# A change to a kernel

A Trainium2 kernel in raw Bass. Each change is traced through the code before it is run; then its result is given, and at the end why.

## The inputs

From the reference program:

~~~python
D_MODEL = 1024
BATCH = 1
SEQ = 256
DEPTH = 2
N_Q_HEADS = 8
N_KV_HEADS = 2
HEAD_DIM = 64
Q_GROUP = N_Q_HEADS // N_KV_HEADS
WINDOW = 128
BLOCK = 128
ROPE_THETA = 500000.0
ROT_DIM = HEAD_DIM // 4
ATTN_WIDTH = N_Q_HEADS * HEAD_DIM
KV_WIDTH = N_KV_HEADS * HEAD_DIM
NEG_INF = -1e30
CONV_WIDTH = D_MODEL // 2
CONV_K = 3
SSM_WIDTH = D_MODEL // 2
SSM_GROUP = 16
SSM_GROUPS = SSM_WIDTH // SSM_GROUP
SSM_STATE = 64
DT_MIN = 1e-3
DT_MAX = 1e-1
N_BRANCH = 3
GATE_WIDTH = N_BRANCH * D_MODEL
FFN_HIDDEN = -(-8 * D_MODEL // (3 * 256)) * 256
NORM_EPS = 1e-6
IN_SIZES = (ATTN_WIDTH, KV_WIDTH, KV_WIDTH, CONV_WIDTH, CONV_WIDTH, CONV_WIDTH, SSM_WIDTH, GATE_WIDTH)
IN_COLS = sum(IN_SIZES)
IN_SPLITS = tuple(int(v) for v in np.cumsum(IN_SIZES)[:-1])
EPS = 1e-6
CHUNK = 128
RET_HEADS = 4
RET_DK = 256
RET_DV = 512
RET_QK = RET_HEADS * RET_DK
RET_V = RET_HEADS * RET_DV
ROPE_BASE = 10000.0
SSD_INNER = 2 * D_MODEL
SSD_HEADDIM = 64
SSD_GROUPS = 4
SSD_STATE = 128
def setup_inputs(seed=0):
    out = dict(first_inputs(seed))
    for name, value in second_inputs(seed + 1).items():
        if name != "x":
            out[name + "_2"] = value
    return out
def setup_inputs(seed=0):
    import zlib
    import numpy as np
    out = dict(_drawn_inputs(seed))
    spreads = {}
    factors = {'b_gate': 5.222,
     'attn_sinks': 2.931,
     'ssm_a_re': 8.0,
     'ssm_b_re': 3.067,
     'ssm_b_im': 3.123,
     'ssm_c_re': 3.103,
     'ssm_c_im': 3.126,
     'conv_b_2': 2.879,
     'd_skip_2': 5.741,
     'ssd_norm_w_2': 3.835,
     'norm_ffn_w_2': 2.796,
     'final_norm_w_2': 2.89}
    for name, (base, spread) in spreads.items():
        noise = np.random.default_rng([zlib.crc32(name.encode()), seed]).standard_normal(out[name].shape)
        drawn = base * np.exp(spread * noise) if base else spread * noise
        out[name] = __import__('jax').numpy.asarray(drawn.astype(out[name].dtype))
    for name, factor in factors.items():
        out[name] = (out[name] * factor).astype(out[name].dtype)
    return out
~~~

## The kernel

This version passes the check below. Parts that the changes do not touch are left out, as marked.

~~~python
from contextlib import ExitStack
import concourse.bass as bass
from concourse import mybir
ALU = mybir.AluOpType
ACT = mybir.ActivationFunctionType
AX_X = mybir.AxisListType.X
F32 = mybir.dt.float32
F32R = mybir.dt.float32r
BF16 = mybir.dt.bfloat16
P = 128
T = 256
D = 1024
KD = D // P
DEPTH = 2
# ... lines 15 to 24 left out
SCORE_BANKS = 0, 1, 2
ROPE_BANKS = 2, 3, 0
N1 = 512 // P
STEP = 4
# ... lines 29 to 40 left out
Z_ORDER = 0, 1, 2, 3, 8, 9, 10, 11, 4, 5, 6, 7, 12, 13, 14, 15
RH = 4
SH, SP_, SG = 32, 64, 4
NI = 16
XB = 24
TRI = 3 * P
# ... lines 47 to 64 left out
for _name, _n in (("ones_d", P), ("ones_i", P), ("ident", P), ("g_mid", KD), ("g_final", KD),
                  ("rope_c", T), ("rope_s", T), ("rope_r", P), ("mask", TRI)):
# ... lines 67 to 71 left out
for _name, _n in (("cos", T), ("sin", T), ("tri", TRI)):
# ... lines 73 to 85 left out
ORDER1 = (
    {
# ... lines 88 to 111 left out
        31: (("scores", 0), ("mask", 0), ("scan",)),
        33: (("scores", 1), ("scores", 2)),
        34: (("mask", 1),),
        35: (("mask", 2), ("scores", 3), ("mask", 3), ("scores", 4)),
        36: (("mask", 4), ("turn",), ("scores", 5)),
        38: (("scores", 6), ("scores", 7), ("mask", 5)),
        39: (("mask", 6), ("mask", 7)),
# ... lines 119 to 130 left out
    {
# ... lines 132 to 152 left out
        32: (("mask", 0), ("mask", 1), ("mask", 2)),
        33: (("scores", 3), ("mask", 3), ("scores", 4)),
        34: (("out_power", 1), ("mask", 4)),
        36: (("out_power", 2), ("scores", 5), ("scores", 6), ("mask", 5)),
        37: (("out_power", 3), ("mask", 6), ("scores", 7), ("mask", 7), ("maxima",)),
# ... lines 158 to 166 left out
            ("pv_copy", 2)),
        50: (("pv_lo", 3), ("pv", 6), ("pv", 7), ("pv_copy", 3)),
    },
)
def tasks1(n):
    return [t for i in range(FI0) for t in (("slab", i),) + ORDER1[n].get(i, ())]
ORDER2 = {
    1: (("rows",),),
    3: (("cb", 0),),
# ... lines 176 to 216 stand in the diff
    after = {0: ("mean",), 1: ("roots",), 2: ("tok",), 3: ("h", 0), 4: ("h", 1), 5: ("h", 2), 6: ("h", 3), 7: ("lows",),
             8: ("plain",), 9: ("moved",), 10: ("dt",), 11: ("dt_copy",), 12: ("dt_rows",), 13: ("softplus",)}
    out = []
    for i in range(X20):
        out.append(("slab", i))
        if i in after:
            out.append(after[i])
        if i == 4:
            out.append(("values", 0))
# ... lines 226 to 237 left out
    for b in range(NI):
# ... lines 239 to 252 left out
def hybrid_kernel(nc, weights, x_t, p_d, c1_d, c2_d, decay_d, out_t):
    with ExitStack() as ctx:
# ... lines 255 to 287 left out
        pick = place("pick", [P, SH])
# ... lines 289 to 294 left out
        def in_arena(name, at, shape, dtype=F32, lead=0):
# ... lines 296 to 308 left out
        prob = in_arena("prob", 34816, [P, HEADS, TRI])
# ... lines 310 to 315 left out
        probt = in_arena("probt", 88064, [P, 2, TRI])
# ... lines 317 to 353 left out
        xs = in_arena("xs", 45056, [P, NI, T])
# ... lines 355 to 357 left out
        s_hi = in_arena("s_hi", 61472, [P, NI, T], F32R, lead=4)
        yr = in_arena("yr", 77824, [P, NI, T])
        s_lo = in_arena("s_lo", 77888, [P, NI, T], F32R, lead=4)
        zq = in_arena("zq", 32896, [P, T])
        lseg3 = in_arena("lseg3", 94208, [P, 2, TRI])
        masks = (lseg[:, 0, :, :], lseg[:, 1, :, :], lseg3[:, :, :])
# ... lines 364 to 373 left out
        rr = in_arena("rr", 103424, [P, 4, T])
        sg = in_arena("sg", 107520, [P, 2, T])
        pr = in_arena("pr", 109568, [P, 2, T])
        dts = place("dts", [P, 12, 2, SH], at=norm_at)
# ... lines 378 to 385 left out
        def par2(name, a=0, b=None):
            lo, hi = P2[name]
            return p2[:, lo + a:hi if b is None else lo + b]
# ... lines 389 to 393 left out
        mid = [ctx.enter_context(nc.psum_tensor(f"mid{i}", [P, 512], F32)) for i in range(4)]
        def sem(name):
            return ctx.enter_context(nc.semaphore(name))
# ... lines 397 to 497 left out
        a_log2 = sem("a_log2")
        a_root2 = sem("a_root2")
        v_qk = sem("v_qk")
        a_dt = sem("a_dt")
        v_dt = sem("v_dt")
        pe_dt = sem("pe_dt")
        pe_xt = sem("pe_xt")
        v_xdt = sem("v_xdt")
        pe_cb = sem("pe_cb")
# ... lines 507 to 513 stand in the diff
        v_ys = sem("v_ys")
        v_flo = sem("v_flo")
        v_gr = sem("v_gr")
        a_rhi = sem("a_rhi")
        v_pr = sem("v_pr")
        a_shi = sem("a_shi")
        a_zlog = sem("a_zlog")
        a_zroot = sem("a_zroot")
        v_z = sem("v_z")
        p_zsq = sem("p_zsq")
# ... lines 524 to 528 left out
        v_slo = sem("v_slo")
        v_mlo2 = sem("v_mlo2")
        block = ctx.enter_context(nc.Block())
        class Layer:
            def __init__(self, second, n):
# ... lines 534 to 537 left out
                self.norm = 2 * self.split
# ... lines 539 to 544 left out
        class Final:
            split = 2 * DEPTH
            norm = 4 * DEPTH
        def ffn_layout(second):
            return (FI_S2, FI_T2, FO_S2, FO_T2) if second else (FI0, FI0, FO_S1, FO_T1)
        class Later:
            def __init__(self, at, it, slabs, tiles, ffn=0):
                self.n, self.norm, self.split, self.it = at.n, at.norm, at.split, it
# ... lines 553 to 591 left out
        def _(pool):
            nc.gpsimd.memset(zpad[:, :], 0.0).then_inc(pad_ok, 1)
            def square(at, b):
# ... lines 595 to 597 left out
                nc.gpsimd.tensor_tensor(sqz[:, b % 4, :], xs[:, b, :], xs[:, b, :], ALU.mult).then_inc(p_zsq, 1)
# ... lines 599 to 612 left out
            pool.wait_ge(v_norm, Final.norm * 3 + 3)
# ... lines 614 to 616 left out
        def _(pe):
            mm = nc.tensor.matmul
            def mean(at, which):
                pe.wait_ge(sum_ok, at.norm + which + 1)
                mm(mid[0][:, 0:T], con1("ones_d"), work[:, 2, :], start=True, stop=True).then_inc(mean_ok, 1)
            def last_mean(part):
                if part == 0:
                    pe.wait_ge(sum_ok, Final.norm + 1)
                    mm(mid[0][:, 0:T], con1("ones_d"), work[:, 2, :], start=True, stop=False)
                else:
                    pe.wait_ge(sq_ok, Final.norm * KD + KD)
# ... lines 628 to 808 left out
            def s5_out(at):
# ... lines 810 to 813 left out
                for blk in range(N1):
                    for j in range(STEP):
                        for q in range(4):
                            pair = blk * 4 + q
# ... lines 818 to 1012 left out
            def ssd_values(at, b):
# ... lines 1014 to 1016 left out
                dst, mask = mid[2 + b % 2], masks[b % 3]
# ... lines 1018 to 1098 left out
        def _(act):
            def split(at, i):
# ... lines 1101 to 1103 left out
                nc.scalar.copy(w_hi[:, slot, :], w_raw[:, slot, :]).then_inc(hi_done, 1)
# ... lines 1105 to 1110 left out
            def gained(at, second, b):
                gain = (par2 if second else par1)("g_ffn", b, b + 1)
                wait_x(act, at, second, 1, b)
                nc.scalar.activation(g_hi[:, b, :], x[:, b, :], ACT.Identity, scale=gain).then_inc(gain_hi, 1)
            def ln_exp():
                nc.scalar.preload_act_table_set("natural_log_exp_and_others")
            def roots_of(at, which):
                act.wait_ge(mean_ok, at.norm + (which + 1))
                nc.scalar.activation(root[:, :], mid[0][:, 0:T], ACT.Ln, bias=EPS).then_inc(log_ok, 1)
                act.wait_ge(log_ok, at.norm + (which + 1))
                nc.scalar.activation(rinv[:, :], root[:, :], ACT.Exp, scale=-0.5).then_inc(root_ok, 1)
            def middle_roots(at):
                act.wait_ge(v_m2, 2)
                nc.scalar.activation(root[:, :], m2[:, :], ACT.Ln).then_inc(log_ok, 1)
                act.wait_ge(log_ok, at.norm + 1)
                nc.scalar.activation(rinv[:, :], root[:, :], ACT.Exp, scale=-0.5).then_inc(root_ok, 1)
            def plain_roots():
                act.wait_ge(meanb_ok, 1)
                nc.scalar.activation(root[:, :], mid[0][:, 0:T], ACT.Ln, bias=EPS).then_inc(logb_ok, 1)
                act.wait_ge(logb_ok, 1)
                nc.scalar.activation(r1[:, :], root[:, :], ACT.Exp, scale=-0.5).then_inc(rootb_ok, 1)
            def cast_h(at, j):
                act.wait_ge(hf_ok, at.split * 4 + (j + 1))
                nc.scalar.copy(h_hi[:, 2 * j:2 * j + 2, :], work[:, 2 * j:2 * j + 2, :]).then_inc(hhi_ok, 1)
            def raw(gain, b):
                nc.scalar.activation(g_hi[:, b, :], x[:, b, :], ACT.Identity, scale=gain[:, b:b + 1]).then_inc(start_hi, 1)
            def residual(at, second, b):
# ... lines 1138 to 1142 left out
                if at.split + 1 == 2 * DEPTH:
                    nc.scalar.activation(xg[:, b, :], x[:, b, :], ACT.Identity, scale=con1("g_final")[:, b:b + 1]).then_inc(xg_ok, 1)
                if at.split + 1 == DEPTH:
                    nc.scalar.activation(sqm[:, b, :], x[:, b, :], ACT.Square, scale=con1("g_mid")[:, b:b + 1]).then_inc(sqm_ok, 1)
            def ffn(at, second):
# ... lines 1148 to 1155 left out
                def pair(now, first):
# ... lines 1157 to 1188 left out
            def prep(at):
                nc.scalar.activation(tiny[:, 0, :], par1("log_dt"), ACT.Exp).then_inc(a_prep, 1)
            def prep_c(at):
                act.wait_ge(v_prep, at.n * 3 + 1)
                nc.scalar.activation(tiny[:, 2, :], tiny[:, 1, :], ACT.Exp).then_inc(a_prep, 1)
                act.wait_ge(v_prep, at.n * 3 + 2)
                nc.scalar.activation(tiny[:, 26, :], tiny[:, 5, :], ACT.Sin).then_inc(a_prep, 1)
                nc.scalar.activation(tiny[:, 27, :], tiny[:, 6, :], ACT.Sin, bias=HALF_PI).then_inc(a_prep, 1)
# ... lines 1197 to 1209 left out
            def turned_copy(at, g):
                part, first = g // 4, 4 * (g % 4)
                act.wait_ge(pe_tr, at.n * 8 + (g + 1))
                nc.scalar.copy(bt[:, part, first:first + 4, :].rearrange("p a s -> p (a s)"), mid[g % 4][:, :]).then_inc(a_bt, 1)
            def lag_copy(at, j):
                act.wait_ge(v_lag, at.n + 1)
                for i in range(j + 1):
                    row = STEP - 1 - (j - i)
# ... lines 1218 to 1228 left out
            def gelu(at):
                nc.scalar.preload_act_table(ACT.Gelu_apprx_tanh)
                for blk in range(N1):
                    act.wait_ge(v_yb, at.n * N1 + (blk + 1))
                    nc.scalar.activation(ysg[:, blk, :].rearrange("p (k j) -> p k j", j=STEP),
                                         u[:, blk, :, :].rearrange("p j k -> p k j"), ACT.Gelu_apprx_tanh).then_inc(a_gelu, 1)
                    act.wait_ge(a_gelu, at.n * N1 + (blk + 1))
                    nc.scalar.copy(ys_hi[:, blk, :], ysg[:, blk, :]).then_inc(a_yshi, 1)
                nc.scalar.preload_act_table(ACT.Sigmoid)
            def probs(at, h):
# ... lines 1239 to 1241 left out
                nc.scalar.copy(probt[:, h % 2, :], mid[1 + h % 2][:, 0:TRI]).then_inc(a_pt, 1)
            def attended(at, a):
                act.wait_ge(pe_pv, at.n * 8 + (2 * a + 2))
                nc.scalar.copy(o_hi[:, a, :], mid[0][:, 0:T]).then_inc(a_ohi, 1)
            def glu_high(at, n):
                act.wait_ge(v_yv, at.n * 2 + (n + 1))
                nc.scalar.copy(yv_hi[:, 2 * n:2 * n + 2, :], yv[:, 2 * n:2 * n + 2, :]).then_inc(a_yvhi, 1)
            def mixed_high(at, n):
                act.wait_ge(v_mg, at.n * 4 + (n + 1))
                nc.scalar.copy(h_hi[:, 2 * n:2 * n + 2, :], work[:, 2 * n:2 * n + 2, :]).then_inc(a_mhi, 1)
            def first_slab(at, i):
# ... lines 1253 to 1264 left out
                elif i < G0:
# ... lines 1266 to 1270 left out
                    if part == 2:
                        wait_out(act, at, i)
                        nc.scalar.copy(cv_hi[:, b, :], cy[:, b % 2, :]).then_inc(a_chi, 1)
# ... lines 1274 to 1294 left out
            for b in range(KD // 2):
                nc.scalar.activation(xd[:, b, :], x[:, b, :], ACT.Identity, scale=gain1[:, b:b + 1]).then_inc(a_xd, 1)
            prep_c(start)
            ln_exp()
            def cast_x(j):
# ... lines 1300 to 1303 left out
                nc.scalar.copy(g_hi[:, 2 * j:2 * j + 2, :], xd[:, 2 * j:2 * j + 2, :]).then_inc(start_hi, 2)
# ... lines 1305 to 1317 left out
            for n in range(DEPTH):
                at = Layer(False, n)
                for task in tasks1(n):
# ... lines 1321 to 1334 left out
                    elif task[0] == "vt_copy":
                        act.wait_ge(pe_v, n + 1)
                        nc.scalar.copy(vrow[:, :, :], mid[1][:, 0:T]).then_inc(a_v, 1)
# ... lines 1338 to 1346 left out
            def values(at, c):
# ... lines 1348 to 1350 left out
                for r in range(2):
                    b = 2 * (c % 2) + r
                    nc.scalar.activation(vr[:, r, c * VCOLS:(c + 1) * VCOLS], acc[b][:, :], ACT.Identity,
                                         scale=rtok[:, r:r + 1]).then_inc(out[b], 2)
            def conv_silu(at, b):
                wait_out(act, at, X20 + b)
                dst = xs[:, b, :] if b < NI else bc[:, (b - NI) // SG, b % SG, :]
                nc.scalar.activation(dst, cv[:, b % 2, :], ACT.Silu).then_inc(a_xs, 1)
            def ret_out(at, h):
                act.wait_ge(pe_ry, at.n * 4 + (h + 1))
                for e in range(2):
                    nc.scalar.copy(yr[:, 4 * h + 2 * e:4 * h + 2 * e + 2, :], mid[e][:, :]).then_inc(a_yr, 1)
                    nc.scalar.activation(sq2[:, 2 * e:2 * e + 2, :], mid[e][:, :], ACT.Square).then_inc(a_yr, 1)
            def z_roots(at, g):
                lo, hi = Z_ROOTS[g]
                act.wait_ge(v_zm, at.n * 4 + hi)
                nc.scalar.activation(rr[:, lo:hi, :], ms[:, lo:hi, :], ACT.Ln).then_inc(a_zlog, 1)
                act.wait_ge(a_zlog, at.n * 3 + (g + 1))
                nc.scalar.activation(rr[:, lo:hi, :], rr[:, lo:hi, :], ACT.Exp, scale=-0.5).then_inc(a_zroot, 1)
            def roots(at, lo, hi):
# ... lines 1371 to 1373 left out
                nc.scalar.activation(rr[:, lo:hi, :], ms[:, lo:hi, :], ACT.Ln).then_inc(a_log2, 1)
                act.wait_ge(a_log2, at.n * 2 + (which + 1))
                nc.scalar.activation(rr[:, lo:hi, :], rr[:, lo:hi, :], ACT.Exp, scale=-0.5).then_inc(a_root2, 1)
            def dt_copy(at):
                act.wait_ge(pe_dt, at.n * 3 + 1)
                nc.scalar.copy(dth[:, :], mid[1][:, 0:T]).then_inc(a_dt, 1)
            def dt(at):
                act.wait_ge(v_dt, at.n * 4 + 2)
                nc.scalar.activation(dts[:, 2, :, :], dts[:, 1, :, :], ACT.Exp, scale=-1.0).then_inc(a_dt, 1)
                nc.scalar.activation(dts[:, 7, 0, :], par2("a_log"), ACT.Exp).then_inc(a_dt, 1)
            def dt_sums(at):
                act.wait_ge(pe_dt, at.n * 3 + 3)
                act.wait_ge(a_xs, at.n * XB + XB)
                nc.scalar.copy(sums[0:SH, :], mid[0][0:SH, P:P + T]).then_inc(a_dt, 1)
                act.wait_ge(a_dt, at.n * 4 + 4)
                act.dma_start(rows_d[at.n, :, :].rearrange("b (n t) -> (b n) t", n=2), sums[0:SH, :]).then_inc(rows_out, 16)
# ... lines 1390 to 1398 left out
                for b in range(2):
                    row_load(at, b)
            def pair(at, b):
                act.wait_ge(rows_in[b % 2], (at.n * 8 + b // 2 + 1) * (32 if b % 2 else 16))
                if b >= 3:
                    act.wait_ge(pe_y2, at.n * 16 + (b - 2))
                elif b == 0:
                    act.wait_ge(v_dt, at.n * 4 + 4)
                mask = masks[b % 3]
# ... lines 1408 to 1419 stand in the diff
                act.wait_ge(v_gr, at.n * 16 + (b + 1))
# ... lines 1421 to 1427 stand in the diff
                    if i % 4 == 3 and i > 4:
                        values(at, i // 4)
                elif X20 <= i < GR20:
                    b = i - X20
                    evac_conv = par2("conv_w", 3 * XB + b, 3 * XB + b + 1)
                    wait_used(act, at, i)
                    if b >= 2:
                        act.wait_ge(a_xs, at.n * XB + (b - 1))
                    nc.scalar.activation(cv[:, b % 2, :], acc[i % 4][:, 0:T], ACT.Identity, scale=evac_conv,
                                         bias=par2("conv_b", b, b + 1)).then_inc(a_cv, 1)
# ... lines 1438 to 1446 left out
                elif Z20 <= i < RO_S:
                    b = i - Z20
                    if b == 0:
                        cast_r(at, NI - 1)
                    evac(at, i, i, yr[:, b, :], acc[i % 4][:, 0:T], ACT.Silu)
                elif RO_S <= i < SO_S and (i - RO_S) % 3 == 0:
# ... lines 1453 to 1456 left out
                    evac(at, i, t, sg[:, n % 2, :], acc[t % 4][:, 0:T], ACT.Tanh, scale=0.5)
                elif SO_S <= i < SO_S + KD:
                    n = i - SO_S
                    evac(at, i, SO_T + n, sgs[:, n, :], acc[(SO_T + n) % 4][:, 0:T], ACT.Tanh, scale=0.5)
# ... lines 1461 to 1463 left out
            for n in range(DEPTH):
                at = Layer(True, n)
                act.dma_start(rdec[:, :, :], decay_d).then_inc(decays, 16)
                for task in tasks2():
# ... lines 1468 to 1479 left out
                    elif task[0] == "tok":
                        act.wait_ge(pe_tok, n + 1)
                        nc.scalar.copy(rtok[:, :], mid[2][:, 0:2]).then_inc(a_tok, 1)
# ... lines 1483 to 1496 left out
                    elif task[0] == "seg":
                        pair(at, task[1])
                    elif task[0] == "z_ln":
                        ln_exp()
                        z_roots(at, task[1])
                    elif task[0] == "z_cast":
# ... lines 1503 to 1506 left out
        def _(dve):
            tt, ts, stt = nc.vector.tensor_tensor, nc.vector.tensor_scalar, nc.vector.scalar_tensor_tensor
            copy = nc.vector.tensor_copy
            ADD, SUB, MUL, MAX, MIN = ALU.add, ALU.subtract, ALU.mult, ALU.max, ALU.min
# ... lines 1511 to 1517 left out
            def split(at, i):
                slot = i % RING
                dve.wait_ge(hi_done, at.slab + (i + 1))
                tt(w_lo[:, slot, :], w_raw[:, slot, :], w_hi[:, slot, :].bitcast(F32), SUB).then_inc(lo_v, 1)
            def gained(at, second, b):
                gain = (par2 if second else par1)("g_ffn", b, b + 1)
                wait_x(dve, at, second, 1, b)
                dve.wait_ge(gain_hi, at.split * KD + (b + 1))
                stt(g_lo[:, b, :], x[:, b, :], gain, g_hi[:, b, :].bitcast(F32), MUL, SUB).then_inc(gain_lo, 1)
            def root_of(at, which):
                step = (at.norm + which) * 3
                dve.wait_ge(root_ok, at.norm + (which + 1))
                stt(rtmp[:, :], mid[0][:, 0:T], EPS, rinv[:, :], ADD, MUL).then_inc(v_norm, 1)
                dve.wait_ge(v_norm, step + 1)
                stt(rtmp[:, :], rtmp[:, :], -0.5, rinv[:, :], MUL, MUL).then_inc(v_norm, 1)
                dve.wait_ge(v_norm, step + 2)
                stt(rinv[:, :], rtmp[:, :], 1.5, rinv[:, :], ADD, MUL).then_inc(v_norm, 1)
            def wait_root(at, which):
                dve.wait_ge(v_norm, (at.norm + which) * 3 + 3)
            def scaled_x(at, gain, dst, j):
                stt(dst[:, 2 * j, :], x[:, 2 * j, :], gain[:, 2 * j:2 * j + 1], rinv[:, :], MUL, MUL)
                stt(dst[:, 2 * j + 1, :], x[:, 2 * j + 1, :], gain[:, 2 * j + 1:2 * j + 2], rinv[:, :], MUL, MUL).then_inc(hf_ok, 1)
# ... lines 1540 to 1542 left out
            def low_h(at, j):
                dve.wait_ge(hhi_ok, at.split * 4 + (j + 1))
                a = slice(2 * j, 2 * j + 2)
                tt(h_lo[:, a, :], work[:, a, :], h_hi[:, a, :].bitcast(F32), SUB).then_inc(h_ok, 1)
            def raw(split_n, gain, b):
                dve.wait_ge(start_hi, split_n * KD + (b + 1))
                stt(g_lo[:, b, :], x[:, b, :], gain[:, b:b + 1], g_hi[:, b, :].bitcast(F32), MUL, SUB).then_inc(start_lo, 1)
# ... lines 1550 to 1574 left out
            def middle_mean():
                dve.wait_ge(meanb_ok, 1)
                ts(m2[:, :], mid[0][:, 0:T], EPS, EPS, ADD, MUL).then_inc(v_m2, 1)
                dve.wait_ge(v_m2, 1)
                tt(m2[:, :], m2[:, :], mid[1][:, 0:T], ADD).then_inc(v_m2, 1)
            def middle_root(at):
                step = at.norm * 3
                dve.wait_ge(root_ok, at.norm + 1)
                tt(rtmp[:, :], m2[:, :], rinv[:, :], MUL).then_inc(v_norm, 1)
                dve.wait_ge(v_norm, step + 1)
                stt(rtmp[:, :], rtmp[:, :], -0.5, rinv[:, :], MUL, MUL).then_inc(v_norm, 1)
                dve.wait_ge(v_norm, step + 2)
                stt(rinv[:, :], rtmp[:, :], 1.5, rinv[:, :], ADD, MUL).then_inc(v_norm, 1)
            def plain_root():
                dve.wait_ge(rootb_ok, 1)
                stt(rtmp[:, :], mid[0][:, 0:T], EPS, r1[:, :], ADD, MUL).then_inc(v_normb, 1)
                dve.wait_ge(v_normb, 1)
                stt(rtmp[:, :], rtmp[:, :], -0.5, r1[:, :], MUL, MUL).then_inc(v_normb, 1)
                dve.wait_ge(v_normb, 2)
                stt(r1[:, :], rtmp[:, :], 1.5, r1[:, :], ADD, MUL).then_inc(v_normb, 1)
# ... lines 1595 to 1605 left out
            def ffn(at, second, own=None):
# ... lines 1607 to 1612 left out
                def pair(now, first):
                    for b in range(2):
# ... lines 1615 to 1630 left out
                        copy(f_hi[:, k, :], f_prod[:, b:b + 1, :]).then_inc(ff_hi, 1)
                        dve.wait_ge(ff_hi, now.ffn + (b + 1))
                        tt(f_lo[:, k, :], f_prod[:, b:b + 1, :], f_hi[:, k, :].bitcast(F32), SUB).then_inc(ff_lo, 1)
# ... lines 1634 to 1663 left out
            def prep(at, own):
# ... lines 1665 to 1669 left out
                ts(tiny[:, 4, :], tiny[:, 3, :], 1.0 / TWO_PI, ROUND, MUL, ADD).then_inc(dve_step, 1)
                dve.wait_ge(dve_step, own.next())
                ts(tiny[:, 7, :], tiny[:, 4, :], -ROUND, None, ADD).then_inc(dve_step, 1)
                a = 3
                for part, b in ((TWO_PI_1, 8), (TWO_PI_2, 9), (TWO_PI_3, 10)):
                    dve.wait_ge(dve_step, own.next())
                    stt(tiny[:, b, :], tiny[:, 7, :], -part, tiny[:, a, :], MUL, ADD).then_inc(dve_step, 1)
                    a = b
                dve.wait_ge(dve_step, own.next())
                ts(tiny[:, 5, :], tiny[:, 10, :], PI_F, -PI_F, MIN, MAX).then_inc(dve_step, 1)
                dve.wait_ge(dve_step, own.next())
                stt(tiny[:, 6, :], tiny[:, 5, :], -1.0, tiny[:, 5, :], MUL, MIN).then_inc(v_prep, 1)
# ... lines 1682 to 1788 left out
            def out_power(at, own, j):
# ... lines 1790 to 1796 left out
                tt(ce[1][:, :, j - 1, :], by_re[:, 1, :, :], by_im[:, 0, :, :], SUB).then_inc(v_ce, 1)
# ... lines 1798 to 1810 left out
            def rot(at, own, j):
# ... lines 1812 to 1825 left out
                tt(flat[1], flat[1], tm[:, 0, :], SUB).then_inc(dve_step, 1)
# ... lines 1827 to 1847 left out
            def ssm_y(at):
                for blk in range(N1):
                    if blk % 2 == 0:
                        dve.wait_ge(pe_y, at.n * N1 + (blk + 2))
# ... lines 1852 to 1854 left out
            def scores(at, h):
                dve.wait_ge(pe_s, at.n * 8 + (h + 1))
                bank, mask = mid[SCORE_BANKS[h % 3]], con1("mask")
# ... lines 1858 to 1861 left out
            def maxima(at, own):
# ... lines 1863 to 1866 left out
                tt(soft[:, 4, :, :], sinks, soft[:, 1, :, :], SUB).then_inc(v_max, 1)
# ... lines 1868 to 1877 left out
            def attended(at, a):
                dve.wait_ge(a_ohi, at.n * 4 + (a + 1))
                tt(o_lo[:, a, :], mid[0][:, 0:T], o_hi[:, a, :].bitcast(F32), SUB).then_inc(v_olo, 1)
            def gelu(at):
                for blk in range(N1):
                    dve.wait_ge(a_yshi, at.n * N1 + (blk + 1))
                    tt(ys_lo[:, blk, :], ysg[:, blk, :], ys_hi[:, blk, :].bitcast(F32), SUB).then_inc(v_yslo, 1)
            def conv_lo(at, b):
                dve.wait_ge(a_chi, at.n * 4 + (b + 1))
                tt(cv_lo[:, b, :], cy[:, b % 2, :], cv_hi[:, b, :].bitcast(F32), SUB).then_inc(v_clo, 1)
            def glu_low(at, n):
                mine = slice(2 * n, 2 * n + 2)
                dve.wait_ge(a_yvhi, at.n * 2 + (n + 1))
                tt(yv_lo[:, mine, :], yv[:, mine, :], yv_hi[:, mine, :].bitcast(F32), SUB).then_inc(v_yvlo, 1)
            def mixed_low(at, n):
                mine = slice(2 * n, 2 * n + 2)
                dve.wait_ge(a_mhi, at.n * 4 + (n + 1))
                tt(h_lo[:, mine, :], work[:, mine, :], h_hi[:, mine, :].bitcast(F32), SUB).then_inc(v_mlo, 1)
            def first_slab(at, own, i):
# ... lines 1897 to 1903 left out
                elif C0 <= i < G0:
                    b, part = (i - C0) // 3, (i - C0) % 3
                    if part == 1:
# ... lines 1907 to 1914 left out
                        ts(y, zpad[:, 8:8 + T], w[2], None, MUL).then_inc(dve_step, 1)
                        dve.wait_ge(dve_step, own.next())
                        stt(y, zpad[:, 7:7 + T], w[1], y, MUL, ADD).then_inc(dve_step, 1)
                        dve.wait_ge(dve_step, own.next())
                        stt(y, zpad[:, 6:6 + T], w[0], y, MUL, ADD).then_inc(dve_step, 1)
# ... lines 1920 to 1972 left out
            for b in range(KD // 2, KD):
                ts(xd[:, b, :], x[:, b, :], gain1[:, b:b + 1], None, MUL).then_inc(v_xd, 1)
            prep_c(start, own)
            split(start, DIRECT)
            for j in range(4):
# ... lines 1978 to 1982 left out
                tt(g_lo[:, 2 * j:2 * j + 2, :], xd[:, 2 * j:2 * j + 2, :], g_hi[:, 2 * j:2 * j + 2, :].bitcast(F32),
                   SUB).then_inc(start_lo, 2)
# ... lines 1985 to 1990 left out
            for n in range(DEPTH):
                at = Layer(False, n)
                for task in tasks1(n):
# ... lines 1994 to 2033 left out
                    elif task[0] == "mask":
# ... lines 2035 to 2045 left out
            def turned(at, own, i):
# ... lines 2047 to 2056 left out
                tt(dst[:, 2 * h, :], dst[:, 2 * h, :], t0, SUB)
                tt(dst[:, 2 * h + 1, :], dst[:, 2 * h + 1, :], t1, ADD).then_inc(v_qk, 1)
                dve.wait_ge(v_qk, at.n * 8 + ((i - Q20) // 2 + 1))
            def conv(at, own, i):
# ... lines 2061 to 2063 left out
                for j in (1, 2, 3):
                    w = par2("conv_w", (3 - j) * XB + b, (3 - j) * XB + b + 1)
                    op = stt(y[:, j:T], bank[:, 0:T - j], w, y[:, j:T], MUL, ADD)
# ... lines 2067 to 2070 left out
            def dt(at, own):
                dve.wait_ge(pe_dt, at.n * 3 + 2)
                tt(dts[:, 0, :, :], mid[0][:, 0:2 * SH].rearrange("p (r h) -> p r h", r=2),
                   par2("dt_b").unsqueeze(1).to_broadcast([P, 2, SH]), ADD).then_inc(dve_step2, 1)
                dve.wait_ge(dve_step2, own.next())
                stt(dts[:, 1, :, :], dts[:, 0, :, :], -1.0, dts[:, 0, :, :], MUL, MAX).then_inc(v_dt, 1)
                dve.wait_ge(a_dt, at.n * 4 + 3)
                e, s, s2, q = (dts[:, k, :, :] for k in (2, 3, 4, 5))
                ts(s, e, 2.0, None, ADD).then_inc(dve_step2, 1)
# ... lines 2080 to 2086 left out
                ts(q, s2, 1.0 / 17, None, MUL).then_inc(dve_step2, 1)
                for k in range(15, 1, -2):
                    dve.wait_ge(dve_step2, own.next())
                    stt(q, q, 1.0 / k, s2, ADD, MUL).then_inc(dve_step2, 1)
                dve.wait_ge(dve_step2, own.next())
                stt(q, q, 1.0, s, ADD, MUL).then_inc(dve_step2, 1)
                dve.wait_ge(dve_step2, own.next())
                tt(q, q, q, ADD).then_inc(dve_step2, 1)
                dve.wait_ge(dve_step2, own.next())
                stt(dts[:, 6, :, :], dts[:, 0, :, :], 0.0, q, MAX, ADD).then_inc(dve_step2, 1)
                dve.wait_ge(dve_step2, own.next())
                stt(dts[:, 8, :, :], dts[:, 6, :, :], -1.0, dts[:, 7, 0, :].unsqueeze(1).to_broadcast([P, 2, SH]),
                    MUL, MUL).then_inc(v_dt, 1)
# ... lines 2100 to 2106 stand in the diff
                    dve.wait_ge(decays, at.n * 16 + 16)
                elif h >= 2:
                    dve.wait_ge(pe_ry, at.n * 4 + (h - 1))
                tt(rp[:, h % 2, :], mid[2][:, 0:TRI], rdec[:, h, :], MUL).then_inc(v_rp, 1)
            def newton(own, m, root_):
                tt(m, m, root_, MUL).then_inc(dve_step2, 1)
                dve.wait_ge(dve_step2, own.next())
                stt(m, m, -0.5, root_, MUL, MUL).then_inc(dve_step2, 1)
                dve.wait_ge(dve_step2, own.next())
                stt(root_, m, 1.5, root_, ADD, MUL).then_inc(dve_step2, 1)
# ... lines 2117 to 2124 left out
            def roots(at, own, lo, hi):
                dve.wait_ge(a_root2, at.n * 2 + (1 if lo == 0 else 2))
                newton(own, ms[:, lo:hi, :], rr[:, lo:hi, :])
            def turned_xs(at, m):
                dve.wait_ge(pe_xt, at.n * 8 + (m + 1))
                for b in range(2):
                    blk = 2 * m + b
                    last = tt(xdt[:, :, blk * P:(blk + 1) * P].rearrange("p r (h c) -> p r h c", h=2),
                              mid[1 + m % 2][:, b * T:(b + 1) * T].rearrange("p (r h c) -> p r h c", r=2, h=2),
                              dts[:, 6, :, 2 * blk:2 * blk + 2].unsqueeze(3).to_broadcast([P, 2, 2, SP_]), MUL)
                last.then_inc(v_xdt, 1)
            def c_times_b(at, g):
                dve.wait_ge(pe_cb, at.n * 4 + (g + 1))
                tt(cbm[:, g, :], mid[0][:, 0:TRI], con2("tri"), MUL).then_inc(v_cb, 1)
            def pair(at, b):
                dve.wait_ge(a_l, at.n * 16 + (b + 1))
# ... lines 2141 to 2147 stand in the diff
                    MUL, ADD).then_inc(v_ys, 1)
            def z_mul(at, b):
                wait_out(dve, at, Z20 + b)
                dve.wait_ge(v_ys, at.n * 16 + (b + 1))
# ... lines 2152 to 2164 stand in the diff
                newton(own, ms[:, lo:hi, :], rr[:, lo:hi, :])
            def low_r(at, b):
                dve.wait_ge(a_rhi, at.n * 16 + (b + 1))
                tt(r_lo[:, b, :], pr[:, b % 2, :], r_hi[:, b, :].bitcast(F32), SUB).then_inc(v_flo, 1)
            def second_slab(at, own, i):
                split(at, i + AHEAD)
                bank = acc[i % 4]
                if Q20 <= i < X20:
                    if i % 2:
# ... lines 2174 to 2176 left out
                elif GR20 <= i < Z20:
                    b = i - GR20
                    y = pr[:, b % 2, :]
                    wait_out(dve, at, i)
                    if b >= 2:
                        dve.wait_ge(v_flo, at.n * NI + (b - 1))
                    tt(y, sg[:, b % 2, :], yr[:, b, :], MUL).then_inc(dve_step2, 1)
                    dve.wait_ge(dve_step2, own.next())
                    tt(y, y, rr[:, b // 4, :], MUL).then_inc(v_gr, 1)
                    if b:
                        low_r(at, b - 1)
                elif i == Z20:
                    low_r(at, NI - 1)
                elif RO_S <= i < SO_S:
                    n, part = (i - RO_S) // 3, (i - RO_S) % 3
                    if part == 2:
# ... lines 2193 to 2195 left out
                        stt(work[:, n, :], sg[:, n % 2, :], 1.0, acc[t % 4][:, 0:T], ADD, MUL).then_inc(out[t % 4], 1)
                elif SO_S + KD <= i < WO_S:
                    n, part = (i - SO_S - KD) // 2, (i - SO_S) % 2
                    if part == 1:
                        t = SO_T + KD + n
                        y = pr[:, n % 2, :]
                        wait_used(dve, at, i)
                        wait_out(dve, at, SO_T + n)
                        stt(y, sgs[:, n, :], 1.0, acc[t % 4][:, 0:T], ADD, MUL).then_inc(out[t % 4], 1)
# ... lines 2205 to 2208 left out
                        ts(m_hi[:, n, :], work[:, n, :], 0.5, None, MUL).then_inc(dve_step2, 1)
                        dve.wait_ge(dve_step2, own.next())
                        stt(m_lo[:, n, :], work[:, n, :], 0.5, m_hi[:, n, :].bitcast(F32), MUL, SUB).then_inc(v_mlo2, 1)
                elif WO_S <= i:
# ... lines 2213 to 2215 left out
                    if i > WO_S:
                        gained(at, True, i - WO_S - 1)
                        if (i - WO_S) % 2 == 0:
                            pair_sum(at.norm + 1, (i - WO_S) // 2 - 1)
            own = Steps()
            for n in range(DEPTH):
                at = Layer(True, n)
                for task in tasks2():
# ... lines 2224 to 2239 left out
                    elif task[0] == "lows":
                        for j in range(4):
                            low_h(at, j)
                        nc.vector.tensor_reduce(pick[:, :], con1("ident").rearrange("p (c h) -> p h c", h=SH), AX_X,
                                                ADD).then_inc(v_dt, 1)
                    elif task[0] == "moved":
                        if n == 0:
                            for b in range(KD):
                                stt(x[:, b, :], x[:, b, :], con1("g_mid")[:, b:b + 1], r1[:, :], MUL, MUL)
# ... lines 2249 to 2252 left out
                    elif task[0] == "ret_m":
                        dve.wait_ge(pe_rm, at.n * 4 + (task[1] + 1))
                        ts(ms[:, task[1], :], mid[3][:, 0:T], EPS, None, ADD).then_inc(v_rm, 1)
# ... lines 2256 to 2265 left out
                    elif task[0] == "pair":
                        pair(at, task[1])
                    elif task[0] == "ys":
                        pair_y(at, task[1])
                    elif task[0] == "z_ms":
                        dve.wait_ge(pe_zm, at.n * 4 + (task[1] + 1))
                        ts(ms[:, task[1], :], mid[1][:, 0:T], EPS, None, ADD).then_inc(v_zm, 1)
                    elif task[0] == "z_nt":
                        z_root(at, own, task[1])
                    elif task[0] == "z_mul":
                        z_mul(at, task[1])
                    elif task[0] == "z_norm":
# ... lines 2278 to 2284 left out
            for j in range(3):
                pair = slice(2 * j, 2 * j + 2)
                tt(work[:, pair, :], xg[:, pair, :], rinv[:, :].unsqueeze(1).to_broadcast([P, 2, T]), MUL).then_inc(hf_ok, 1)
# ... lines 2288 to 2321 left out
    at = 0
# ... lines 2323 to 2451 left out
~~~

## The check

Each version is built for the chip and then run in the instruction-level simulator with its race detector on. The run must end, and the outputs must be finite and agree with the reference within bounds. A version can fail by a data race, a semaphore race, a deadlock, NaN or inf, wrong values, a read of memory that it has not written, or a refusal by the build. The simulator fills memory that was never written with NaN and refuses most reads of bytes that still belong to an earlier tile.

## Change 1, to the kernel above

~~~diff
--- before.py
+++ after.py
@@ -176,41 +176,41 @@
     5: (("cb", 1), ("seg", 0),),
     7: (("cb", 2),),
     9: (("cb", 3), ("seg", 1),),
-    13: (("pair", 0), ("pair", 1), ("seg", 2),),
+    11: (("pair", 0),),
+    13: (("pair", 1), ("seg", 2),),
     14: (("pair_y", 0), ("pair_y", 1),),
     15: (("ys", 0), ("ys", 1), ("pair", 2), ("seg", 3),),
-    16: (("z_mul", 0), ("z_mul", 1),),
-    17: (("pair", 3), ("seg", 4),),
-    18: (("pair_y", 2), ("pair_y", 3),),
-    19: (("ys", 2), ("ys", 3), ("seg", 5), ("pair", 4),),
-    20: (("z_mul", 2), ("seg", 6), ("pair", 5),),
-    21: (("pair_y", 4), ("pair_y", 5), ("z_mul", 3),),
-    22: (("ys", 4), ("ys", 5), ("seg", 7), ("pair", 6),),
-    23: (("z_mul", 4), ("seg", 8), ("z_mul", 5),),
-    24: (("pair", 7), ("z_m", 0), ("z_ms", 0),),
-    25: (("pair_y", 6), ("pair_y", 7), ("z_ln", 0), ("pair", 8), ("z_nt", 0),),
-    26: (("ys", 6), ("ys", 7), ("seg", 9),),
-    27: (("z_mul", 6), ("pair", 9), ("seg", 10), ("z_mul", 7),),
-    28: (("pair_y", 8), ("pair_y", 9), ("pair", 10),),
-    29: (("ys", 8), ("ys", 9), ("seg", 11),),
-    30: (("z_mul", 8), ("pair", 11), ("seg", 12), ("z_m", 1), ("z_ms", 1), ("z_mul", 9), ("z_norm", 0),
-         ("z_cast", 0), ("z_norm", 1), ("z_cast", 1),),
-    31: (("pair_y", 10), ("pair_y", 11), ("pair", 12), ("z_low", 0), ("z_low", 1),),
-    32: (("ys", 10), ("ys", 11), ("seg", 13), ("z_norm", 2), ("z_cast", 2), ("z_norm", 3), ("z_cast", 3),),
-    33: (("z_mul", 10), ("pair", 13), ("seg", 14), ("z_mul", 11), ("z_low", 2), ("z_low", 3),),
-    34: (("pair_y", 12), ("pair_y", 13), ("pair", 14),),
-    35: (("ys", 12), ("ys", 13), ("seg", 15), ("z_mul", 12),),
-    36: (("z_mul", 13), ("pair", 15), ("z_m", 2), ("z_ms", 2),),
-    37: (("pair_y", 14), ("pair_y", 15), ("z_ln", 1), ("z_nt", 1),),
-    38: (("ys", 14), ("ys", 15), ("z_norm", 4), ("z_cast", 4), ("z_norm", 5), ("z_cast", 5), ("z_mul", 14),),
-    39: (("z_mul", 15), ("z_low", 4), ("z_norm", 6), ("z_cast", 6), ("z_low", 5), ("z_norm", 7), ("z_cast", 7),),
-    40: (("z_low", 6), ("z_norm", 8), ("z_cast", 8), ("z_low", 7), ("z_norm", 9), ("z_cast", 9),),
-    41: (("z_low", 8), ("z_norm", 10), ("z_cast", 10), ("z_low", 9), ("z_norm", 11), ("z_cast", 11), ("z_m", 3),
-         ("z_ms", 3),),
-    42: (("z_ln", 2), ("z_low", 10), ("z_nt", 2), ("z_low", 11),),
-    43: (("z_norm", 12), ("z_cast", 12), ("z_norm", 13), ("z_cast", 13),),
-    44: (("z_low", 12), ("z_norm", 14), ("z_cast", 14), ("z_low", 13), ("z_norm", 15), ("z_cast", 15),),
-    45: (("z_low", 14), ("z_low", 15),),
+    16: (("pair", 3), ("seg", 4), ("z_mul", 0),),
+    17: (("pair_y", 2), ("pair_y", 3), ("z_mul", 1), ("pair", 4),),
+    18: (("ys", 2), ("ys", 3), ("seg", 5), ("z_mul", 2),),
+    19: (("pair", 5), ("seg", 6), ("z_mul", 3),),
+    20: (("pair_y", 4), ("pair_y", 5), ("pair", 6),),
+    21: (("ys", 4), ("ys", 5), ("seg", 7), ("z_mul", 4),),
+    22: (("pair", 7), ("seg", 8), ("z_mul", 5),),
+    23: (("pair_y", 6), ("pair_y", 7), ("pair", 8), ("z_m", 0), ("z_ms", 0),),
+    24: (("ys", 6), ("ys", 7), ("seg", 9), ("z_ln", 0), ("z_nt", 0),),
+    25: (("pair", 9), ("seg", 10), ("z_mul", 6),),
+    26: (("pair_y", 8), ("pair_y", 9), ("pair", 10), ("z_mul", 7),),
+    27: (("ys", 8), ("ys", 9), ("seg", 11), ("z_mul", 8),),
+    28: (("pair", 11), ("seg", 12), ("z_mul", 9),),
+    29: (("pair_y", 10), ("pair_y", 11), ("pair", 12), ("z_m", 1), ("z_ms", 1), ("z_norm", 0),),
+    30: (("ys", 10), ("ys", 11), ("seg", 13), ("z_cast", 0), ("z_norm", 1),),
+    31: (("pair", 13), ("seg", 14), ("z_mul", 10), ("z_cast", 1), ("z_low", 0),),
+    32: (("pair_y", 12), ("pair_y", 13), ("pair", 14), ("z_mul", 11), ("z_low", 1),),
+    33: (("ys", 12), ("ys", 13), ("seg", 15), ("z_mul", 12), ("z_norm", 2),),
+    34: (("pair", 15), ("z_mul", 13), ("z_cast", 2),),
+    35: (("pair_y", 14), ("pair_y", 15), ("z_m", 2), ("z_ms", 2), ("z_norm", 3), ("z_low", 2),),
+    36: (("ys", 14), ("ys", 15), ("z_cast", 3), ("z_ln", 1), ("z_mul", 14),),
+    37: (("z_nt", 1), ("z_mul", 15), ("z_low", 3),),
+    38: (("z_norm", 4), ("z_norm", 5), ("z_norm", 6),),
+    39: (("z_cast", 4), ("z_cast", 5), ("z_cast", 6), ("z_norm", 7), ("z_norm", 8), ("z_low", 4),),
+    40: (("z_m", 3), ("z_ms", 3), ("z_cast", 7), ("z_cast", 8), ("z_norm", 9), ("z_low", 5), ("z_low", 6),),
+    41: (("z_ln", 2), ("z_cast", 9), ("z_norm", 10), ("z_norm", 11), ("z_low", 7),),
+    42: (("z_nt", 2), ("z_cast", 10), ("z_cast", 11), ("z_low", 8),),
+    43: (("z_norm", 12), ("z_norm", 13), ("z_low", 9),),
+    44: (("z_cast", 12), ("z_cast", 13), ("z_norm", 14), ("z_norm", 15), ("z_low", 10),),
+    45: (("z_cast", 14), ("z_cast", 15), ("z_low", 11), ("z_low", 12), ("z_low", 13),),
+    46: (("z_low", 14), ("z_low", 15),),
 }
 Z_ROOTS = (0, 1), (1, 3), (3, 4)
 def tasks2():
@@ -507,7 +507,6 @@
         v_cb = sem("v_cb")
         rows_out = sem("rows_out")
         rows_in = [sem(f"rows_in{j}") for j in range(2)]
-        a_seg = sem("a_seg")
         a_l = sem("a_l")
         v_m = sem("v_m")
         pe_y2 = sem("pe_y2")
@@ -1408,12 +1407,10 @@
                 for n in range(2):
                     h = 2 * b + n
                     row = upto[b % 2][n]
-                    nc.scalar.activation(mask[:, n, 0:T], row, ACT.Relu, scale=-1.0, bias=dts[:, 9, 0, h:h + 1])
-                    last = nc.scalar.activation(mask[:, n, T:TRI], row[:, P:T], ACT.Relu, scale=-1.0,
+                    nc.scalar.activation(mask[:, n, 0:T], row, ACT.Exp, bias=dts[:, 9, 0, h:h + 1])
+                    last = nc.scalar.activation(mask[:, n, T:TRI], row[:, P:T], ACT.Exp,
                                                 bias=dts[:, 9, 1, h:h + 1])
-                last.then_inc(a_seg, 1)
-                act.wait_ge(a_seg, at.n * 16 + (b + 1))
-                nc.scalar.activation(mask, mask, ACT.Exp, scale=-1.0).then_inc(a_l, 1)
+                last.then_inc(a_l, 1)
                 if b + 2 < NI:
                     row_load(at, b + 2)
             def cast_r(at, b):
@@ -1421,7 +1418,7 @@
                 nc.scalar.copy(r_hi[:, b, :], pr[:, b % 2, :]).then_inc(a_rhi, 1)
             def cast_s(at, j):
                 act.wait_ge(v_pr, at.n * 16 + (j + 1))
-                nc.scalar.copy(s_hi[:, Z_ORDER[j], :], pr[:, j % 2, :]).then_inc(a_shi, 1)
+                nc.scalar.copy(s_hi[:, Z_ORDER[j], :], xs[:, Z_ORDER[j], :]).then_inc(a_shi, 1)
             def second_slab(at, i):
                 split(at, i + AHEAD)
                 if i < Q20:
@@ -2100,7 +2097,8 @@
             def dt_sums(at):
                 dve.wait_ge(pe_dt, at.n * 3 + 3)
                 dve.wait_ge(a_dt, at.n * 4 + 4)
-                copy(dts[:, 9, :, :], mid[0][:, 2 * SH:4 * SH].rearrange("p (r h) -> p r h", r=2)).then_inc(v_dt, 1)
+                ts(dts[:, 9, :, :], mid[0][:, 2 * SH:4 * SH].rearrange("p (r h) -> p r h", r=2), -1.0, None,
+                   MUL).then_inc(v_dt, 1)
             def ret_scores(at, h):
                 dve.wait_ge(pe_rs, at.n * 4 + (h + 1))
                 if h == 0:
@@ -2141,7 +2139,7 @@
                 if b == 0:
                     dve.wait_ge(v_cb, at.n * 4 + 4)
                 both = cbm[:, b // 4, :].unsqueeze(1).to_broadcast([P, 2, TRI])
-                tt(masks[b % 3], masks[b % 3], both, MUL).then_inc(v_m, 1)
+                stt(masks[b % 3], masks[b % 3], 1.0, both, MIN, MUL).then_inc(v_m, 1)
             def pair_y(at, b):
                 dve.wait_ge(pe_y2, at.n * 16 + (b + 1))
                 stt(xs[:, b, :], xs[:, b, :], par2("d_skip", b, b + 1), mid[2 + b % 2][:, 0:T],
@@ -2152,13 +2150,11 @@
                 tt(xs[:, b, :], xs[:, b, :], yr[:, b, :], MUL).then_inc(v_z, 1)
             def z_norm(at, j):
                 blk = Z_ORDER[j]
-                if j >= 2:
-                    dve.wait_ge(v_slo, at.n * NI + (j - 1))
-                stt(pr[:, j % 2, :], xs[:, blk, :], par2("norm", blk, blk + 1), rr[:, blk // 4, :], MUL, MUL).then_inc(v_pr, 1)
+                stt(xs[:, blk, :], xs[:, blk, :], par2("norm", blk, blk + 1), rr[:, blk // 4, :], MUL, MUL).then_inc(v_pr, 1)
             def z_low(at, j):
                 blk = Z_ORDER[j]
                 dve.wait_ge(a_shi, at.n * 16 + (j + 1))
-                tt(s_lo[:, blk, :], pr[:, j % 2, :], s_hi[:, blk, :].bitcast(F32), SUB).then_inc(v_slo, 1)
+                tt(s_lo[:, blk, :], xs[:, blk, :], s_hi[:, blk, :].bitcast(F32), SUB).then_inc(v_slo, 1)
             def z_root(at, own, g):
                 lo, hi = Z_ROOTS[g]
                 dve.wait_ge(a_zroot, at.n * 3 + (g + 1))
~~~

### Trace

1. Hunks, in order.
 - ORDER2: re-times pair, pair_y, ys, seg, z_mul, z_m, z_ms, z_ln, z_nt, z_norm, z_cast, z_low; adds keys 11 and 46.
 - Semaphore list: `a_seg` dropped.
 - ACT `pair`: four Relu plus one Exp per mask become direct Exp with a bias; `a_l` is now raised by the fourth activation; the `a_seg` wait goes. Touches `masks[b % 3]`, `upto[b % 2]`, `dts[:, 9]`.
 - `cast_s`: source `pr` becomes `xs`.
 - DVE `dt_sums`: `dts[:, 9]` is negated.
 - DVE `pair`: `tt` MUL becomes `stt` MIN 1.0, MUL.
 - `z_norm`: in place in `xs`; its `v_slo` wait goes. `z_low`: source `xs`.

2. ORDER2, seg against pair_y. `pair` waits `pe_y2` at b-2 for b >= 3. seg 3 is at 15 with pair_y 0 at 14; seg 5 at 18 with pair_y 2 at 17; seg 9 at 24 with pair_y 6 at 23; seg 15 at 33 with pair_y 12 at 32. Each producer is listed earlier. DVE pair b needs seg b: pair 0 at 11 with seg 0 at 5, pair 8 at 23 with seg 8 at 22, pair 15 at 34 with seg 15 at 33. Pair 0 also waits `v_cb` for 4, and cb 3 is at 9. pair_y 2 and 3 at 17 follow pair 3 at 16; pair_y 14 and 15 at 35 follow pair 15 at 34. No cycle appears here.

3. ORDER2, z tasks. z_mul b needs `v_ys` at b+1 from the same DVE queue: ys 2 precedes z_mul 2 in key 18, ys 8 precedes z_mul 8 in key 27, and ys 14 precedes z_mul 14 in key 36. z_mul also waits on slab Z20+b. The old list had z_mul 1 at key 16, so, if slabs advance one per key, Z20+b falls by key 15+b; every new z_mul sits at 16+b or later (19 for b=3, 37 for b=15). z_m 0 to 3 at 23, 29, 35, 40 follow the last z_mul of their group. z_nt 0, 1, 2 at 24, 37, 42 precede z_norm 0, 4, 12 at 29, 38, 43. z_low 15 moves to 46; the loop that emits keys is left out.

4. ACT `pair`, values. The old form was exp(-relu(cum_s - row_t)). With `dts[:, 9]` negated, the new one is exp(row_t - cum_s), then min 1. Both agree: where the exponent is non-positive MIN leaves the value, and otherwise both give 1. Can the upper half overflow? With up to 127 steps of decay on the non-causal side the exponent could exceed 88 and give +Inf; MIN turns that into 1 and the zero in `cbm` removes it. Finite results are therefore kept, but an intermediate inf depends on `a_log` and `dt_b`, whose draws are not printed. That remains a possibility, not a finding.

5. ACT `pair`, the removed wait. The block `act.wait_ge(a_seg, at.n * 16 + (b + 1))` had two jobs: it held the in-place Exp behind the Relus, and it stood before `row_load(at, b + 2)`. The first job is gone with the in-place pass. Who does the second now?
 Trip b=0: the four activations read `upto[0][0]` and `upto[0][1]`; the last raises `a_l`; then `row_load(at, 2)` is called. Pair 2 reads `upto[b % 2]` = `upto[0]` and waits `rows_in[0]`, so that load refills the very rows that b=0 reads.
 Trip b=1: activations read `upto[1]`, then `row_load(at, 3)` refills `upto[1]`. Middle trip b=7: row 9 goes into `upto[1]`. Last loading trip b=13: row 15 goes into `upto[1]`.

6. Does queue order on ACT cover it? The Trainium skill's PSUM page separates engine instructions from sequencer ones: the sequencer waits only for earlier instructions to be dispatched, not completed. Its DMA page says that any semaphore wait for a DMA happens on the issuing sequencer; the DMA engines themselves do not wait. So a DMA issued from ACT can write `upto[0]` while the queued Exp activations still read it. The same function family shows the guarded form: `dt_sums` runs `nc.scalar.copy(sums...)`, then `act.wait_ge(a_dt, at.n * 4 + 4)`, and only then `act.dma_start(rows_d...)`.

7. Could another wait close it? The `rows_in` wait at the top of `pair` proves that the earlier load arrived, not that its readers finished. `pe_y2` for b >= 3 concerns pair b-3. The `a_l` increment is waited on by DVE `pair`, not by ACT before the load in the printed code. The body of `row_load` falls in lines left out; it cannot name `a_seg`, since that semaphore is deleted, and the diff does not change it. A wait on `a_l` inside it would have been superfluous in the old code, where `a_seg` already covered every read of `upto`. On the printed lines, the write after read is unordered.

8. Old code check of the same place: the Exp after the wait read only `mask`, never `row`, so the load could safely be issued beside it. The new Exp reads `row` directly. That is the exact difference.

9. `a_l` from the last activation: the PSUM page calls ScalarE strict FIFO, and the old `last.then_inc(a_seg)` covered the same four writes. DVE `pair` waits `a_l` at b+1, so the mask reads follow.

10. DVE `pair`: `stt(mask, mask, 1.0, both, MIN, MUL)` has an immediate scalar and two SBUF tensors on full partitions, which is legal. `ts` in `dt_sums` reads one PSUM input and writes SBUF, still raising `v_dt`; ACT pair 0 waits `v_dt` at 4.

11. `z_norm` in place: could GpSimd's `square` still read `xs[:, blk, :]`? z_norm needs `rr`, which comes through `a_zroot`, `v_zm`, `pe_zm` and so the squares; the PE wait behind `pe_zm` is left out. `cast_s` waits `v_pr` at j+1 and `z_low` waits `a_shi` at j+1, closing the two reads of `xs`. The old `v_slo` wait protected a two-slot `pr`; each block now has its own `xs` slot. `xs` ends at 45056+16384 = 61440, below `s_hi` at 61472.

12. `s_lo[:, blk]` lies 80 bytes past `yr[:, blk]`, so it also touches `yr` of block blk+1. z_low 3 (block 3) at 37 follows z_mul 4 at 21, and z_low 7 (block 11) at 41 follows z_mul 12 at 33. This causes no loss.

13. Weighing: the refill of `upto` against unfinished activations is met first, at b=0 of the first second-kind layer, on any schedule the race detector judges by ordering. The intermediate inf is second and input-dependent. The forecast is a data race between the row load DMA and the Exp reads, with the hidden body of `row_load` as the remaining doubt.

Verdict before the run: it fails with a data race (chance of passing: 22 in 100).

### Result

The version produced NaN or inf.

~~~text
NonfiniteError: dt.float32@even_136_set+128:[[512, 128], [1, 128]]_acted has 1 nonfinite elements, 0.006103515625%
~~~

## Trying a fix

Step 4 named this overflow. The message's offset 128 and 128 by 128 elements fit `row[:, P:T]` of an even pair; 0.0061 percent is one element. MIN follows Exp, too late. Restoring Relu before Exp bounds the argument, and its `a_seg` wait also guards step 5's `row_load`.

~~~diff
--- before.py
+++ after.py
@@ -508,4 +508,5 @@
         rows_out = sem("rows_out")
         rows_in = [sem(f"rows_in{j}") for j in range(2)]
+        a_seg = sem("a_seg")
         a_l = sem("a_l")
         v_m = sem("v_m")
@@ -1408,8 +1409,10 @@
                     h = 2 * b + n
                     row = upto[b % 2][n]
-                    nc.scalar.activation(mask[:, n, 0:T], row, ACT.Exp, bias=dts[:, 9, 0, h:h + 1])
-                    last = nc.scalar.activation(mask[:, n, T:TRI], row[:, P:T], ACT.Exp,
+                    nc.scalar.activation(mask[:, n, 0:T], row, ACT.Relu, scale=-1.0, bias=dts[:, 9, 0, h:h + 1])
+                    last = nc.scalar.activation(mask[:, n, T:TRI], row[:, P:T], ACT.Relu, scale=-1.0,
                                                 bias=dts[:, 9, 1, h:h + 1])
-                last.then_inc(a_l, 1)
+                last.then_inc(a_seg, 1)
+                act.wait_ge(a_seg, at.n * 16 + (b + 1))
+                nc.scalar.activation(mask, mask, ACT.Exp, scale=-1.0).then_inc(a_l, 1)
                 if b + 2 < NI:
                     row_load(at, b + 2)
@@ -2098,6 +2101,5 @@
                 dve.wait_ge(pe_dt, at.n * 3 + 3)
                 dve.wait_ge(a_dt, at.n * 4 + 4)
-                ts(dts[:, 9, :, :], mid[0][:, 2 * SH:4 * SH].rearrange("p (r h) -> p r h", r=2), -1.0, None,
-                   MUL).then_inc(v_dt, 1)
+                copy(dts[:, 9, :, :], mid[0][:, 2 * SH:4 * SH].rearrange("p (r h) -> p r h", r=2)).then_inc(v_dt, 1)
             def ret_scores(at, h):
                 dve.wait_ge(pe_rs, at.n * 4 + (h + 1))
@@ -2140,5 +2142,5 @@
                     dve.wait_ge(v_cb, at.n * 4 + 4)
                 both = cbm[:, b // 4, :].unsqueeze(1).to_broadcast([P, 2, TRI])
-                stt(masks[b % 3], masks[b % 3], 1.0, both, MIN, MUL).then_inc(v_m, 1)
+                tt(masks[b % 3], masks[b % 3], both, MUL).then_inc(v_m, 1)
             def pair_y(at, b):
                 dve.wait_ge(pe_y2, at.n * 16 + (b + 1))
~~~

Exp now takes only arguments at or below zero, so it cannot overflow, and `a_seg` orders all reads of `upto` before its refill. The positive bias in `dts[:, 9]` matches `scale=-1.0`. The new `ORDER2` and the in-place `z_norm` stay. They were not shown sound by the stopped run: key 46 and the longer life of `xs` rest on left-out lines and could hide a deadlock or a race. Chance of passing: 77 in 100.

The patched version passed the check.

The pass confirms the repair as a whole: the nonfinite value is gone and, with it, nothing else that the check reports remains. It was not run on a chip. This cures the overflow by bounding the exponent again. It gives up the direct `Exp`, the late MIN and the dropped `a_seg` wait, but keeps the new `ORDER2` and the in-place `z_norm`. No run isolates the `upto` race, so the need for `a_seg` there is unproven.

## Why change 1 failed

The deciding rule comes from the message and the check: a nonfinite value on the way fails, even if a later clamp and a zero mask would discard it. Before the change, `Relu` stood ahead of `Exp` with `scale=-1.0`, so no masked entry reached a positive exponent. A chip would probably be unharmed by this Inf, if MIN of Inf and 1.0 gives 1 there; this was not run on a chip.

The trace in hindsight. Step 4 stopped short. It had the exponent and the possible +Inf, but set them down as "a possibility, not a finding" because the draws of `a_log` and `dt_b` are not printed. It did not weigh that the check lists "NaN or inf" among the failures. The removed `ACT.Relu`, and the added MIN, showed that positive exponents were expected; only their size was open.

Step 13 ranked a race first, as met "on any schedule". In each trip the Exp stands before `row_load(at, b + 2)`, so an Inf at b=0 would come before any such race. The message points to an even pair, but which one overflows cannot be told from the printed lines, so they do not settle which of the two would be met first. The race of steps 5 to 7 is neither reported nor refuted, since the hidden `row_load` may hold a wait. The patched version removes that doubt with `act.wait_ge(a_seg, ...)` after the reads of `row`.

Step 12 omitted that, by the printed offsets and `lead=4`, `s_lo` ends at 94288, 80 bytes into `lseg3`. It is harmless here: the last pair using that mask is 14, whose `pair_y` is at key 35, before `z_low` 15 at key 46.

To carry over. When a clamp before an exponential is moved behind it, bound the exponent over the masked entries too: a later MIN or zero mask does not remove an Inf that the check sees in the activation's own output.
